# A change to a kernel

A Trainium2 kernel in raw Bass. Each change is traced through the code before it is run; then its result is given, and at the end why.

## The inputs

From the reference program:

~~~python
D_MODEL = 1024
BATCH = 1
SEQ = 512
DEPTH = 1
N_HEADS = 8
HEAD_DIM = 64
ATT_WIDTH = N_HEADS * HEAD_DIM
PATTERNS = ((128, 1), (512, 4), (2048, 16))
SSM_GROUPS = 16
SSM_GROUP_CH = 16
SSM_WIDTH = SSM_GROUPS * SSM_GROUP_CH
SSM_STATE = 64
D_FF = 2048
CONV_W = 3
IN_WIDTH = 3 * ATT_WIDTH + SSM_WIDTH + 2 * D_MODEL
EPS = 1e-6
NEG_INF = -1e30
DEPTH_2 = 2
MIX_WIDTH = D_MODEL
ATTN_HEADS = 8
ATTN_HEAD_DIM = 64
ATTN_DIM = ATTN_HEADS * ATTN_HEAD_DIM
CONV_DIM = D_MODEL // 4
CONV_WIDTH = 3
POOL_WINDOWS = (2, 4, 8, 16)
N_POOL_GROUPS = len(POOL_WINDOWS)
POOL_DIM = D_MODEL // 4
POOL_GD = POOL_DIM // N_POOL_GROUPS
D_FF_2 = 2816
Q_BLOCK = 128
RMS_EPS = 1e-6
SPLIT_SIZES = (ATTN_DIM, ATTN_DIM, ATTN_DIM, CONV_DIM, CONV_DIM, CONV_DIM, POOL_DIM)
IN_PROJ_WIDTH = sum(SPLIT_SIZES)
SPLIT_POINTS = tuple(int(v) for v in np.cumsum(SPLIT_SIZES)[:-1])
_drawn_inputs = setup_inputs
def setup_inputs(seed=0):
    out = dict(first_inputs(seed))
    for name, value in second_inputs(seed + 1).items():
        if name != "x":
            out[name + "_2"] = value
    return out
def setup_inputs(seed=0):
    import zlib
    import numpy as np
    out = dict(_drawn_inputs(seed))
    spreads = {}
    factors = {'g_mix': 8.0,
     'b_gate': 8.0,
     'a_re': 64.0,
     'a_im': 60.408,
     'log_dt': 64.0,
     'b_re': 64.0,
     'b_im': 64.0,
     'c_re': 64.0,
     'c_im': 64.0,
     'b_glu': 8.0,
     'g_ffn': 6.137,
     'b_conv': 8.0}
    for name, (base, spread) in spreads.items():
        noise = np.random.default_rng([zlib.crc32(name.encode()), seed]).standard_normal(out[name].shape)
        drawn = base * np.exp(spread * noise) if base else spread * noise
        out[name] = __import__('jax').numpy.asarray(drawn.astype(out[name].dtype))
    for name, factor in factors.items():
        out[name] = (out[name] * factor).astype(out[name].dtype)
    return out
~~~

## The kernel

This version passes the check below. Parts that the changes do not touch are left out, as marked.

~~~python
from collections import namedtuple
from contextlib import ExitStack
import concourse.bass as bass
from concourse import mybir
F32 = mybir.dt.float32
F32R = mybir.dt.float32r
ALU = mybir.AluOpType
ACT = mybir.ActivationFunctionType
P = 128
T = 512
D = 1024
DC = D // P
EPS = 1e-6
HEADS, HD = 8, 64
HEAD_PAIRS = HEADS // 2
TB = T // P
ATT_SCALE = HD ** -0.5
LAYERS = 2
# ... lines 19 to 23 left out
HALF2 = 11
# ... lines 25 to 57 left out
NORMS = 3 * LAYERS + 1
# ... lines 59 to 74 left out
def program(nc, d):
    ctx = ExitStack()
    with ctx:
# ... lines 78 to 88 left out
        h_hi = sb("h_hi", [P, HALF2, T], F32R)
        h_lo = sb("h_lo", [P, HALF2 + 1, T], F32R)
# ... lines 91 to 118 left out
        f_sq, gf_sq, f_acc, cross, cross_acc, gf_acc = (slot(n) for n in range(6))
# ... lines 120 to 171 left out
        banks = [ctx.enter_context(nc.psum_tensor(n, [P, T], F32)) for n in
                 ("unit_bank0", "unit_bank1", "stat_bank", "score0", "score1", "mix0", "mix1", "out_bank")]
        unit_bank, stat_bank, score, mix, out_bank = banks[0:2], banks[2], banks[3:5], banks[5:7], banks[7]
        square_sum, gf_sum, cross_sum = out_bank[:, 0:TB], mix[0][:, 0:TB], mix[0][:, TB:2 * TB]
        root_u = mix[0][:, 3 * TB:4 * TB]
        f_run, gf_run, cross_run = score[0][:], score[1][:], mix[0][:]
        first_f_run, first_gf_run = mix[0][:], mix[1][:]
        z_bank = banks[3:7]
        halves = (slice(0, T // 2), slice(T // 2, T))
        half_bank, half_rows = (unit_bank[1], unit_bank[0]), (stat_bank, mix[0])
        sum_bank = (mix[1], *score, unit_bank[0])
        root_last = out_bank[:, TB:2 * TB]
# ... lines 184 to 189 stand in the diff
        cols_loaded, masks_loaded = sem("cols_loaded"), sem("masks_loaded")
        ada_loaded = [sem(f"ada_loaded{i}") for i in range(DC)]
        second_loaded = [sem(f"second_loaded{i}") for i in range(DC)]
        third_loaded = sem("third_loaded")
        x0_sums, x0_root, x0_inverse, x0_spread = (
# ... lines 195 to 212 left out
        unit_done = sem("unit_done")
        taken = [sem(f"taken{i}") for i in range(2)]
# ... lines 215 to 223 left out
        fsq_ready = sem("fsq_ready")
        fsq_added = sem("fsq_added")
# ... lines 226 to 259 left out
        vec_step, act_step = sem("vec_step"), sem("act_step")
# ... lines 261 to 267 left out
        def tab(name, a=0, b=None):
            at, n = TABS[name]
            return tabs[:, at + a:at + (n if b is None else b)]
# ... lines 271 to 276 left out
        def ffn2(l, s, half=0):
# ... lines 278 to 289 left out
        def _(sp_eng):
# ... lines 291 to 296 left out
            def load_pairs(p0, w, first, pairs):
                n = w.shape[2]
                with e.Fori(0, pairs) as i:
# ... lines 300 to 420 left out
            for c in (*POOL_SUMS, DC - 1):
                if c in POOL_SUMS:
                    e.wait_ge(x_summed, DC + POOL_SUMS.index(c) + 1)
                else:
                    e.wait_ge(x_ready, DC * (NORMS - 1) + 1)
# ... lines 426 to 428 left out
        def _(e):
# ... lines 430 to 480 left out
            e.sem_inc(turn_ready, 1)
# ... lines 482 to 538 left out
        def _(e):
            def unit(p, s, hi, lo, ks, bank=None, first=0, before=None, signal=True, free=1, begin=True, end=True):
                bank = unit_bank[s] if bank is None else bank
                if signal is True or signal == "first":
                    e.wait_ge(lo_ready, 2 * p + s + 1)
                    e.wait_ge(taken[s], p + free)
                for n, k in enumerate(ks):
                    if before:
                        before(n)
                    wh = w_hi[:, s, (first + n) * P:(first + n + 1) * P]
                    wl = w_lo[:, s, (first + n) * P:(first + n + 1) * P]
                    last = n == len(ks) - 1
                    e.matmul(bank[:], wh, hi(k), start=begin and n == 0, stop=False)
                    e.matmul(bank[:], wh, lo(k), start=False, stop=False)
                    mm = e.matmul(bank[:], wl, hi(k), start=False, stop=end and last)
                if signal is True or signal == "last":
                    mm.then_inc(unit_done, 1)
# ... lines 556 to 559 left out
            def from_h(k):
                return h_hi[:, k, :]
            def from_h_lo(k):
                return h_lo[:, k, :]
            EIGHT = range(DC)
            def in_unit(p, s, free=1):
                unit(p, s, from_u, from_u_lo, EIGHT, free=free)
# ... lines 567 to 573 left out
            def group_rest(s, c, last=False):
                mm = e.matmul(group_bank[s][:], group_weights(s)[0][:, c * P:(c + 1) * P], u_lo[:, c, :], start=False,
                              stop=last)
                if last:
                    mm.then_inc(unit_done, 1)
            def group_low(s, c, last=False):
                mm = e.matmul(group_bank[s][:], group_weights(s)[1][:, c * P:(c + 1) * P], u_hi[:, c, :], start=False,
                              stop=last)
                if last:
                    mm.then_inc(unit_done, 1)
            def keep_warm(n, bank=score[0]):
                for _ in range(n):
                    e.matmul(bank[:, 0:P], tab("ident"), tab("ident"), start=True, stop=True)
            def token_sums(sums, src, first=True, last=True, blocks=range(TB)):
                for b in blocks:
                    mm = e.matmul(sums[:, b:b + 1], src[:, b * P:(b + 1) * P], tab("ones", 0, 1),
                                  start=first and b == 0, stop=last and b == TB - 1)
# ... lines 591 to 596 left out
            def spread(n, inv, bank):
                e.wait_ge(inverse_ready, n)
                for b in range(TB):
                    mm = e.matmul(bank[:, b * P:(b + 1) * P], inv[:, b:b + 1].broadcast_to([P, P]), tab("ident"),
                                  start=True, stop=True)
                mm.then_inc(spread_ready, 1)
            def third_high(p, c):
# ... lines 604 to 606 left out
                for w in (w_hi, w_lo):
                    e.matmul(unit_bank[0][:], w[:, 0, c * P:(c + 1) * P], u_hi[:, c, :],
                             start=c == 0 and w is w_hi, stop=False)
            def third_rest(p, early):
                for c in range(early):
                    e.matmul(unit_bank[0][:], w_hi[:, 0, c * P:(c + 1) * P], u_lo[:, c, :], start=False, stop=False)
                unit(p, 0, from_u, from_u_lo, range(early, DC), first=early, signal="last", begin=False)
            def first_units(q, inserts={}):
# ... lines 615 to 625 left out
                for c in EIGHT:
                    e.wait_ge(uhi_ready, DC * (1 + q) + c + 1)
                    for w in (first_hi, first_lo):
                        for s in range(2):
                            e.matmul(score[s][:], w[:, s, c * P:(c + 1) * P], u_hi[:, c, :],
                                     start=c == 0 and w is first_hi, stop=False)
# ... lines 632 to 636 left out
            def last_unit(r, p, n_k):
                def half_products(hf, inserts):
                    bank, cs = half_bank[hf], halves[hf]
# ... lines 640 to 644 left out
                    for k in range(n_k):
# ... lines 646 to 648 left out
                        e.matmul(bank[:, cs], wh, h_hi[:, k, cs], start=k == 0, stop=False)
                        e.matmul(bank[:, cs], wh, h_lo[:, k, cs], start=False, stop=False)
                        mm = e.matmul(bank[:, cs], wl, h_hi[:, k, cs], start=False, stop=k == n_k - 1)
# ... lines 652 to 657 left out
                def sums_of_rest(hf):
                    e.wait_ge(fsq_added, (DC - 1) * (r + 1))
                    sums(hf, f_acc, True)
                def sums_of_last(hf):
                    e.wait_ge(half_squared, hf + 1)
                    sums(hf, gf_sq, False).then_inc(half_summed, 1)
# ... lines 664 to 686 left out
            def first_norm():
# ... lines 688 to 691 left out
                first_units(FIRST_OF_NORM, {3: sums, 4: lambda: spread(1, inv_f, stat_bank),
                                            6: lambda: spread(2, inv_u, mix[1])})
            def norm(r, p):
                e.wait_ge(fsq_added, (DC - 1) * (r + 1))
                token_sums(square_sum, f_acc, last=False)
                keep_warm(3)
                e.wait_ge(fsq_ready, 2 * DC * r + 2 * (DC - 1) + 1)
                token_sums(square_sum, f_sq, first=False).then_inc(sums_ready, 1)
# ... lines 700 to 703 left out
                if r:
                    mm = token_sums(cross_sum, cross_acc)
                mm.then_inc(cross_sums, 1)
                keep_warm(4)
                first_units(FIRST_OF_NORM + r, {0: lambda: third_high(p, 0), 1: lambda: third_high(p, 1),
                                                6: lambda: spread(2 * r + 2, inv_u, out_bank)})
# ... lines 710 to 719 stand in the diff
                for i in range(TB):
                    mm = e.transpose(out_bank[:, i * P:(i + 1) * P], vT_st[:, i * P:(i + 1) * P], tab("ident"))
                mm.then_inc(done, 1)
            def mixer2(l):
                pm = mix2(l)
# ... lines 725 to 734 left out
                def head_pair(j):
# ... lines 736 to 757 left out
                    unit(pm + 2 * j + 1, 1, from_u, from_u_lo, range(DC // 2), signal="first", end=False)
# ... lines 759 to 761 left out
                    unit(pm + 2 * j + 1, 1, from_u, from_u_lo, range(DC // 2, DC), first=DC // 2, signal="last", begin=False)
# ... lines 763 to 782 left out
                with e.Fori(0, DC // 2) as i:
                    unit(pm + MIX2_IN + i, 0, from_h, from_h_lo, EIGHT,
                         before=cat_chunk)
                    unit(pm + MIX2_IN + i, 1, from_h, from_h_lo, EIGHT)
# ... lines 787 to 793 left out
            def turn_ada(m, bank, blocks):
                e.wait_ge(row_ready, m + 1)
                for b in range(blocks):
                    mm = e.transpose(bank[:, b * P:(b + 1) * P], ada_row[m][:, b * P:(b + 1) * P], tab("ident"))
                mm.then_inc(mod_turned, 1)
            def sum_rows(bank):
                e.wait_ge(ada_added, 6 * DC)
                for q in range(4):
                    mm = e.matmul(bank[32 * q:32 * q + 32, :], tab("ones", 0, 32), shift_sum[:, q * T:(q + 1) * T],
                                  start=True, stop=True)
                mm.then_inc(ada_used, 1)
            def reduce_ada(bank, added, src, n):
                e.wait_ge(ada_added, added)
                for c in range(n):
                    mm = e.matmul(bank[:, c:c + 1], src[:, c * P:(c + 1) * P], tab("ones", 0, 1), start=True,
# ... lines 809 to 811 left out
            for _ in range(8):
                e.matmul(mix[1][:], cols[:, 0:P], cols[:, 0:T], start=True, stop=True)
# ... lines 814 to 833 left out
            def both(product, c, ready=None, last=False):
                if ready is not None:
                    e.wait_ge(ready, c + 1)
                for s in range(2):
                    product(s, c, last) if last else product(s, c)
# ... lines 839 to 876 left out
            def inputs():
                e.wait_ge(B_ready, 4)
                e.wait_ge(us_chunked, 16 * 4 * STRIDE)
                for n, bank in enumerate((*score, *mix)):
                    for m in range(4):
                        i = 4 * (n % 2) + m
                        mm = e.matmul(bank[:, m * P:(m + 1) * P], B_turn[:, n // 2, i, :], us_chunk[:, i, :],
                                      start=True, stop=True)
                    mm.then_inc(bu_done, 1)
            def within_stride(n):
# ... lines 887 to 889 left out
                for m in range(4):
                    for part in range(2):
                        mm = e.matmul(stat_bank[0:32, m * P:(m + 1) * P], B_grown[:, part, 4 * n + m, 0, :],
                                      C_grown[:, part, 4 * n + m, 0:STRIDE, :].rearrange("p m c -> p (m c)"),
                                      start=part == 0, stop=part == 1)
                mm.then_inc(k_done, 1)
            def outputs(n):
# ... lines 897 to 900 left out
                for m in range(4):
                    i, at = 4 * n + m, m * P
                    e.matmul(stat_bank[:, at:at + P], within[:, i, :], us_chunk[:, i, :], start=True, stop=False)
                    for part in range(2):
                        mm = e.matmul(stat_bank[:, at + 1:at + P],
                                      C_grown[:, part, i, 1:STRIDE + 1, :].rearrange("p m c -> p (m c)"),
                                      states[:, part, i, 0:CHUNKS - 1], start=False, stop=part == 1)
# ... lines 908 to 918 left out
            def turn_probs(j, n):
# ... lines 920 to 923 left out
                for i in range(b + 1):
                    mm = e.transpose(mix[h][:, i * P:(i + 1) * P], nsc[:, h, i * P:(i + 1) * P], tab("ident"))
# ... lines 926 to 978 left out
            for c in EIGHT:
                p, s = MERGE1 + c // 2, c % 2
                unit(p, s, lambda k: h_hi[:, 5 + k, :], lambda k: h_lo[:, 4 + k, :], range(2),
                     bank=score[s], signal="first")
                unit(p, s, lambda k: h_hi[:, 7 + k, :], lambda k: h_lo[:, k, :], range(4), first=2,
                     signal="last")
            for c in EIGHT:
                unit(OUT1 + c // 2, c % 2, from_u, from_u_lo, EIGHT,
# ... lines 987 to 991 left out
            token_sums(square_sum, x_acc, last=False)
# ... lines 993 to 1001 left out
            for half in range(2):
                p0 = FFN1 + half * FFN1_HALF
                if half == 0:
                    unit(p0 + 1, 0, from_u, from_u_lo, EIGHT)
                    in_unit(p0 + 1, 1)
                with e.Fori(2 - 2 * half, HALF1) as i:
# ... lines 1008 to 1011 left out
                down(p0 + HALF1, HALF1 * half, HALF1)
            first_norm()
            for l in range(LAYERS):
                for s_ffn in range(2):
                    k_norm = 2 * s_ffn
                    for half in range(2):
                        p0 = ffn2(l, s_ffn, half)
                        if half == 0:
                            if l == 0 and s_ffn == 0:
                                unit(p0 + 1, 0, from_u, from_u_lo, EIGHT)
                            in_unit(p0 + 1, 1)
                        with e.Fori(2 - 2 * half, HALF2) as i:
                            in_unit(p0 + i, 0)
# ... lines 1025 to 1031 stand in the diff
                        last_unit(r, p, HALF2)
                    else:
                        norm(r, (ffn2(l + 1, 0) if s_ffn else mix2(l)) + 1)
                    if s_ffn == 0:
                        mixer2(l)
        @block.scalar
        def _(e):
# ... lines 1039 to 1041 left out
            def refill(p, s, n=D):
                if not isinstance(p, int) or p > 0:
                    e.wait_ge(unit_done, 2 * p + s - 1)
# ... lines 1045 to 1047 left out
            def square(q, c):
                if c >= 2:
                    e.wait_ge(sq_used, DC * q + c - 1)
                e.activation(sq[:, c % 2, :], x[:, c, :], ACT.Square).then_inc(sq_ready, 1)
            def token_root(out, src):
                e.activation(out, src, ACT.Sqrt, bias=eps[:], scale=1.0 / D).then_inc(root_ready, 1)
            def f_squares(p, s, part, c, g):
                e.wait_ge(taken[s], p + 2)
                settled()
                fc = part[:, bass.ds(c, 1), :].rearrange("p a t -> p (a t)")
                e.activation(f_sq, fc, ACT.Square).then_inc(fsq_ready, 1)
                if g is not None:
                    e.activation(gf_sq, fc, ACT.Square, scale=g(c)).then_inc(fsq_ready, 1)
# ... lines 1061 to 1063 left out
            def norm(r, p, part, g):
                ahead = r < NORMS - 1
                g = g if ahead else None
                def pair(i):
                    for s in range(2):
                        refill(p + i + 1, s, D if r in (2, 5) or r == 0 else RING)
                        f_squares(p + i, s, part, 2 * i + s, g)
                with e.Fori(0, DC // 2 - 2) as i:
# ... lines 1072 to 1079 left out
                f_squares(p, 0, part, DC - 2, g)
                if not ahead:
                    for hf, cs in enumerate(halves):
                        e.wait_ge(half_taken, hf + 1)
                        e.activation(gf_sq[:, cs], part[:, DC - 1, cs], ACT.Square).then_inc(half_squared, 1)
                        at = slice(2 * hf, 2 * hf + 2)
                        e.wait_ge(half_summed, hf + 1)
                        e.activation(root_last[:, at], square_sum[:, at], ACT.Sqrt, bias=eps[:],
                                     scale=1.0 / D).then_inc(half_root, 1)
# ... lines 1089 to 1091 left out
                        e.dma_start(d["out"][c][:, halves[1]], x[:, c, halves[1]]).then_inc(out_stored, 16)
                    for n, c in enumerate(PE_SUMS):
                        e.wait_ge(x_joined, n + 1)
                        e.activation(x[:, c, halves[1]], sum_bank[n][:, halves[1]], ACT.Copy).then_inc(x_copied, 1)
                        if n:
# ... lines 1097 to 1103 stand in the diff
                    e.wait_ge(x_ready, DC * r + c + 1)
                    gain = col("norm_g", 2 * r * DC + c)
                    e.activation(u_hi[:, c, :], x[:, c, :], ACT.Identity, scale=gain).then_inc(uhi_ready, 1)
                    if c == 0:
                        e.wait_ge(cross_sums, r + 1)
                        n = 2 * TB if r else TB
                        e.activation(totals[:, 0:n], mix[0][:, 0:n], ACT.Copy).then_inc(totals_ready, 1)
                    if c < DC - 2:
                        e.activation(u_all[:, c, :], x[:, c, :], ACT.Identity, scale=gain).then_inc(u_full, 1)
# ... lines 1113 to 1118 left out
            def first_norm(p):
                def high(p, s, c):
# ... lines 1121 to 1124 left out
                    e.activation(uc, xc, ACT.Identity, scale=final_gain[:, bass.ds(c, 1)]).then_inc(uhi_ready, 1)
                def squares(p, s, c):
                    high(p, s, c)
                    xc = x[:, bass.ds(c, 1), :].rearrange("p a t -> p (a t)")
                    e.activation(f_sq, xc, ACT.Square).then_inc(fsq_ready, 1)
                    e.activation(gf_sq, xc, ACT.Square, scale=col("g_final", c)).then_inc(fsq_ready, 1)
# ... lines 1131 to 1134 left out
                with e.Fori(0, DC // 2 - 2) as i:
# ... lines 1136 to 1151 left out
                e.activation(rstd[:], mix[1][:], ACT.Copy).then_inc(rstd_ready, 1)
# ... lines 1153 to 1168 left out
            for c in range(DC):
                e.activation(x_sq[:, c, :], x[:, c, :], ACT.Square).then_inc(x_squared, 1)
# ... lines 1171 to 1174 left out
            e.activation(root_x, score[1][:, 0:TB], ACT.Sqrt, bias=eps[:], scale=1.0 / D).then_inc(x0_root, 1)
# ... lines 1176 to 1188 left out
            for s in range(2):
                e.wait_ge(unit_done, s + 1)
                e.activation(us[:, s, :].rearrange("p (s k) -> p s k", s=STRIDE),
                             unit_bank[s].rearrange("p (k s) -> p s k", s=STRIDE), ACT.Copy).then_inc(taken[s], 1)
            def stage_q(bank):
                e.activation(q_st, bank[:], ACT.Copy, scale=-ATT_SCALE).then_inc(taken[0], 1)
            refill(in_pair(0, 1), 0)
            stage_q(group_bank[2])
            for n, bank in enumerate((score[0], *mix, out_bank)):
                e.wait_ge(B_turned, n + 1)
                e.activation(slot(12 + n), bank[:], ACT.Copy).then_inc(B_ready, 1)
            def gate(s, g):
                settled()
                e.activation(gates[:, bass.ds(g, 1), :].rearrange("p a t -> p (a t)"), unit_bank[s][:],
# ... lines 1203 to 1206 left out
            def heads(j):
                def exps(n):
                    b, h = divmod(n, 2)
                    W = (b + 1) * P
                    e.wait_ge(s_biased, 8 * j + n + 1)
                    e.activation(nsc[:, h, 0:W], nsc[:, h, 0:W], ACT.Exp, bias=stat[:, n:n + 1],
                                 scale=-1.0).then_inc(p_ready, 1)
                def divide(n):
                    b, h = divmod(n, 2)
                    W = (b + 1) * P
                    e.wait_ge(p_weighted, 8 * j + n + 1)
                    e.activation(nsc[:, h, 0:W], nsc[:, h, 0:W], ACT.Identity,
                                 scale=stat[:, 16 + n:17 + n]).then_inc(p_scaled, 1)
                last = j == HEAD_PAIRS - 1
                refill(in_pair(j, 1), 1)
                e.activation(k_st, unit_bank[1][:], ACT.Copy).then_inc(taken[1], 1)
                refill(in_pair(j, 2), 0)
                e.activation(vT_st, unit_bank[0][:], ACT.Copy).then_inc(taken[0], 1)
                if j:
                    take_out(j - 1)
                else:
                    for n, bank in enumerate((*score, *mix)):
                        e.wait_ge(bu_done, n + 1)
                        e.activation(f[:, n, :], bank[:], ACT.Copy).then_inc(bu_ready, 1)
                for n, (p, s) in enumerate(((2, 1), (3, 0), (3, 1), (4, 0))):
                    refill(in_pair(j, p), s)
                    if n < 3 or last:
                        gate(s if n < 3 else 0, 3 * j + n)
                    else:
                        e.wait_ge(s_done, 8 * j + 8)
                        stage_q(unit_bank[0])
# ... lines 1238 to 1241 left out
                    if last and n in (1, 2):
# ... lines 1243 to 1283 left out
            def squares_along(q, p0, refills):
# ... lines 1285 to 1294 left out
                for hf, cs in enumerate(halves):
# ... lines 1296 to 1299 left out
                    e.activation(sq[:, (DC - 1) % 2, cs], x[:, DC - 1, cs], ACT.Square).then_inc(x_half_squared, 1)
# ... lines 1301 to 1304 left out
            e.activation(root_f, square_sum, ACT.Sqrt, bias=eps[:], scale=1.0 / D).then_inc(x1_root, 1)
# ... lines 1306 to 1314 left out
            for half in range(2):
                p0 = FFN1 + half * FFN1_HALF
                def hidden1(i, first=False):
# ... lines 1318 to 1322 left out
                    else:
                        e.wait_ge(unit_done, 2 * (p0 + i) + 1)
# ... lines 1325 to 1346 left out
            for l in range(LAYERS):
                for s_ffn in range(2):
                    e.preload_act_table_set("silu_and_others")
                    r = 3 * l + 2 * s_ffn + 1
                    for half in range(2):
                        p0 = ffn2(l, s_ffn, half)
                        h0 = 16 + 44 * l + 22 * s_ffn + HALF2 * half
                        def hidden(i, n, ahead=True):
# ... lines 1355 to 1362 left out
                            e.wait_ge(hidden_ready, h0 - 16 + i + 1)
# ... lines 1364 to 1389 left out
                    for j in range(HEAD_PAIRS):
                        J = HEAD_PAIRS * l + j
                        def size(h, n):
                            b = WIDEST_FIRST[n]
                            W = (b + 1) * P
                            e.wait_ge(z_done, 8 * J + TB * h + n + 1)
                            e.activation(softp[:, b, 0:W], z_bank[b][:, 0:W], ACT.Abs).then_inc(act_step, 1)
                        def shrunk(h, n, step):
# ... lines 1398 to 1400 left out
                            e.activation(az, az, ACT.Exp, scale=-1.0).then_inc(act_step, 1)
# ... lines 1402 to 1441 left out
                    for m in range(2):
                        e.wait_ge(pool_done, 2 * l + m + 1)
                        settled()
                        e.activation(h_hi[:, 6 + m, :], score[m][:], ACT.Identity,
                                     scale=col("pool_scale", 2 * l + m)).then_inc(phi_ready, 1)
# ... lines 1447 to 1450 left out
        def _(e):
# ... lines 1452 to 1455 left out
            def passed():
                e.sem_inc(vec_passed, 1)
            def flat(ap):
                return ap.rearrange("p a t -> p (a t)")
            for free in (*taken, o_taken, o2_taken):
                e.sem_inc(free, 1)
# ... lines 1462 to 1468 left out
            e.sem_inc(prep_ready, 1)
# ... lines 1470 to 1556 left out
            def add_ada(k, loaded, added, src, halves, total):
# ... lines 1558 to 1560 left out
                for q, bank in enumerate(halves):
                    w = src[:, q * T:(q + 1) * T]
                    out = total[:, q * T:(q + 1) * T] if k == DC - 1 else bank[:]
                    if k:
                        e.scalar_tensor_tensor(out, w, c_act[:, k:k + 1], bank[:], ALU.mult, ALU.add).then_inc(ada_added, 1)
# ... lines 1566 to 1578 left out
            def take_half(half):
# ... lines 1580 to 1587 left out
                e.sem_inc(mod_ready, 1)
# ... lines 1589 to 1607 left out
            e.sem_inc(B_padded, 1)
# ... lines 1609 to 1671 left out
            def heads(j):
                def score_bias(n):
                    b, h = divmod(n, 2)
                    W = (b + 1) * P
# ... lines 1676 to 1679 left out
                def weigh(n):
                    b, h = divmod(n, 2)
                    W = (b + 1) * P
# ... lines 1683 to 1686 left out
                def take_probs(n):
# ... lines 1688 to 1691 left out
                    e.tensor_copy(pT(h, b).rearrange("p i t -> p (i t)"), mix[h][:, 0:(b + 1) * P]).then_inc(
# ... lines 1693 to 1702 left out
                for n in range(0, 2 * TB, 2):
# ... lines 1704 to 1715 left out
                    if n >= 4 and j == 0:
                        grow(C_grown, STRIDE + 1, per_state("c_re"), per_state("c_im"), True, (n // 2 - 2,), (4, 6))
                        if n == 6:
                            e.sem_inc(C_ready, 1)
# ... lines 1720 to 1751 left out
            for i in range(DC // 2):
                for s in range(2):
# ... lines 1754 to 1757 left out
                    e.wait_ge(unit_done, 2 * p + s + 1)
                    step(e.tensor_tensor(stat_bank[:], score[s][:], g_ssm, ALU.mult))
                    e.tensor_tensor(slot(25), unit_bank[s][:], g_att, ALU.mult).then_inc(taken[s], 1)
                    e.wait_ge(taken[s], p + 2)
                    e.tensor_tensor(out_bank[:], stat_bank[:], slot(25), ALU.add).then_inc(merged_ready, 1)
                    add_ada(c, 32, 0, ada_gate[:, c % 4, :], mix, gate_sum)
# ... lines 1764 to 1767 left out
            def take_update(p, s, c, gate):
                xc = flat(x[:, bass.ds(c, 1), :])
                e.wait_ge(unit_done, 2 * p + s + 1)
                e.scalar_tensor_tensor(xc, unit_bank[s][:], mod[:, bass.ds(gate + c, 1)], xc, ALU.mult,
                                       ALU.add).then_inc(taken[s], 1)
            def last_update(p, gate):
                c = DC - 1
                e.wait_ge(unit_done, 2 * p + 2)
                for cs, done in zip(halves, (x_half_taken, taken[1])):
                    e.scalar_tensor_tensor(x[:, c, cs], unit_bank[1][:, cs], mod[:, gate + c:gate + c + 1], x[:, c, cs],
                                           ALU.mult, ALU.add).then_inc(done, 1)
            step(e.memset(stat_bank[:], 0.0))
            for k in range(DC):
                add_ada(k, 64, 2 * DC, ada_shift[k % 3], (*score, *mix), shift_sum)
                if k:
# ... lines 1783 to 1785 left out
                    e.sem_inc(sq_used, 1)
# ... lines 1787 to 1789 left out
            def gated_update(p0, gate):
                with e.Fori(0, DC // 2) as i:
# ... lines 1792 to 1797 left out
            e.sem_inc(mod_ready, 1)
# ... lines 1799 to 1809 left out
            e.sem_inc(prep_ready, 1)
            for half in range(2):
                p0 = FFN1 + half * FFN1_HALF
                def hidden1(i, first=False):
# ... lines 1814 to 1829 left out
                    else:
                        e.wait_ge(unit_done, 2 * (p0 + i) + 2)
                        e.tensor_tensor(ffn_h, unit_bank[1][:], ffn_s, ALU.mult).then_inc(taken[1], 1)
# ... lines 1833 to 1837 left out
                if half == 0:
                    for i in range(1, HALF1):
                        for k in range(2 * i - 2, 2 * i if i <= DC // 2 else 2 * i - 2):
                            add_ada(k, 80, 6 * DC, ada_gate[:, k % 4, :], mix, gate2_sum)
# ... lines 1842 to 1844 left out
                else:
                    with e.Fori(0, HALF1) as i:
# ... lines 1847 to 1849 left out
            def last_halves(g):
# ... lines 1851 to 1859 left out
                def scale(hf, c, out, done):
# ... lines 1861 to 1866 left out
                for c in range(DC):
# ... lines 1868 to 1871 left out
                    scale(0, c, f[:, c, halves[0]], f_scaled)
                e.wait_ge(half_spread, 2)
                for c in range(DC - 1):
                    scale(1, c, f[:, c, halves[1]], f_scaled if c in POOL_SUMS else t_ready)
                c, cs = DC - 1, halves[1]
                step(e.scalar_tensor_tensor(unit_bank[1][:, cs], f[:, c, cs], g(c), half_rows[1][:, cs], ALU.mult,
                                            ALU.mult))
                e.tensor_tensor(x[:, c, cs], unit_bank[1][:, cs], x[:, c, cs], ALU.add).then_inc(x_ready, 1)
            def norm(r, p, take, part, g, update):
                ahead, crossed = r < NORMS - 1, 0 < r < NORMS - 1
                e.wait_ge(unit_done, 2 * p + 1)
# ... lines 1883 to 1885 left out
                if crossed:
                    e.memset(cross_run, 0.0)
# ... lines 1888 to 1890 left out
                def add_gf(c, out):
                    e.wait_ge(fsq_ready, 2 * (DC * r + c) + 2)
                    step(e.tensor_tensor(out, gf_run, gf_sq, ALU.add))
                def cross_of(c, fc):
                    settled()
                    step(e.scalar_tensor_tensor(cross, row(x, c), g(c), fc, ALU.mult, ALU.mult))
                def add_cross(out):
# ... lines 1898 to 1907 stand in the diff
                    if crossed:
                        add_cross(cross_acc if ahead_of_last == 1 else cross_run)
                    if ahead_of_last == 1:
                        return
                    e.wait_ge(fsq_ready, 2 * DC * r + (2 if ahead else 1) * c + 1)
                    step(e.tensor_tensor(f_acc if ahead_of_last == 2 else f_run, f_run, f_sq, ALU.add))
                    if ahead:
                        add_gf(c, gf_run)
                    e.sem_inc(fsq_added, 1)
                with e.Fori(0, DC // 2 - 1) as i:
                    turn = step.enter(i, 2 * ((2 if crossed else 0) + 1 + ahead))
                    for s in range(2):
                        chunk(p + i, s, 2 * i + s)
                step.at = turn + (DC // 2 - 1) * 2 * ((2 if crossed else 0) + 1 + ahead)
                p = p + DC // 2 - 1
                chunk(p, 0, DC - 2, 2)
                if not ahead:
                    last_halves(g)
                    return
                chunk(p, 1, DC - 1, 1)
                e.wait_ge(root_ready, 2 * r + 1)
                e.reciprocal(inv_f, root_f).then_inc(inverse_ready, 1)
                add_gf(DC - 1, gf_acc)
                e.sem_inc(cross_ready, 1)
                e.wait_ge(spread_ready, 2 * r + 1)
                for c in range(DC):
                    update(c)
                    if c == 5:
                        e.wait_ge(root_ready, 2 * r + 2)
                        e.reciprocal(inv_u, root_u).then_inc(inverse_ready, 1)
# ... lines 1938 to 1942 left out
            def take_x(p, s, c):
                xc = flat(x[:, bass.ds(c, 1), :])
                e.scalar_tensor_tensor(xc, unit_bank[s][:], mod[:, bass.ds(40 + c, 1)], xc, ALU.mult,
                                       ALU.add).then_inc(taken[s], 1)
            def take_f(p, s, c):
                fc = flat(f[:, bass.ds(c, 1), :])
                e.tensor_tensor(fc, unit_bank[s][:], fc, ALU.add).then_inc(taken[s], 1)
            def take_new(p, s, c):
                settled()
                e.tensor_copy(flat(f[:, bass.ds(c, 1), :]), unit_bank[s][:]).then_inc(taken[s], 1)
            def first_norm(p):
                e.wait_ge(unit_done, 2 * p + 1)
# ... lines 1955 to 1957 left out
                def chunk(p, s, c, own=True, final=False):
                    e.wait_ge(unit_done, 2 * p + s + 1)
# ... lines 1960 to 1965 left out
                    e.wait_ge(fsq_ready, 2 * c + 1)
                    step(e.tensor_tensor(f_acc if final else first_f_run, first_f_run, f_sq, ALU.add))
                    e.wait_ge(fsq_ready, 2 * c + 2)
                    step(e.tensor_tensor(gf_acc if final else first_gf_run, first_gf_run, gf_sq, ALU.add))
                    e.sem_inc(cross_ready if final else fsq_added, 1)
                with e.Fori(0, DC // 2 - 1) as i:
# ... lines 1972 to 1992 left out
            def post_norm(g):
                def update(c):
                    step(e.scalar_tensor_tensor(scaled_bank[c % 2][:], f[:, c, :], g(c), stat_bank[:], ALU.mult,
                                                ALU.mult))
                    e.tensor_tensor(x[:, c, :], scaled_bank[c % 2][:], x[:, c, :], ALU.add).then_inc(x_ready, 1)
# ... lines 1998 to 2008 stand in the diff
                        p0 = ffn2(l, s_ffn, half)
                        h0 = 16 + 44 * l + 22 * s_ffn + HALF2 * half
                        def hidden(i, first=False):
                            p, banks = p0 + i, score if first else unit_bank
                            done, at = (first_done, 2 * (FIRST_OF_NORM + r - 1)) if first else (unit_done, 2 * p)
# ... lines 2014 to 2019 left out
                            e.wait_ge(silu_ready, h0 + i + 1)
# ... lines 2021 to 2025 left out
                            e.wait_ge(hhi_ready, h0 + i + 1)
                            e.tensor_tensor(flat(h_lo[:, bass.ds(i, 1), :]), ffn_h,
                                            as32(flat(h_hi[:, bass.ds(i, 1), :])), ALU.subtract).then_inc(h_ready, 1)
                        if half == 0:
                            hidden(0, True)
# ... lines 2031 to 2037 stand in the diff
                    pm, r = mix2(l), 3 * l + 2
                    A, B = padded[:, 0, :], padded[:, 1, :]
                    Z = 16
                    lower, upper = slice(0, 64), slice(64, P)
# ... lines 2042 to 2063 left out
                    def take(p, s, out):
                        e.wait_ge(unit_done, 2 * p + s + 1)
                        e.tensor_tensor(out, unit_bank[s][:], rstd[:], ALU.mult).then_inc(taken[s], 1)
                    def take_q(j):
                        p = pm + 2 * j
                        e.wait_ge(unit_done, 2 * p + 1)
                        e.scalar_tensor_tensor(q_st, unit_bank[0][:], ATT_SCALE, rstd[:], ALU.mult,
# ... lines 2071 to 2074 left out
                    def head_pair(j):
                        J = HEAD_PAIRS * l + j
                        last = j == HEAD_PAIRS - 1
# ... lines 2078 to 2083 left out
                        def sum_kept(h, n):
# ... lines 2085 to 2087 left out
                            down = kept[:, b, 0:W][:, ::-1]
                            e.tensor_tensor_scan(down, carry[:, T - W:T][:, ::-1], down, 1e30, ALU.mult,
# ... lines 2090 to 2111 left out
                        def take_k():
                            take(pm + 2 * j + 2, 1, f[:, HEAD_PAIRS + 1, :] if last else k_st)
# ... lines 2114 to 2116 left out
                        take(pm + 2 * j + 1, 1, f[:, j, :])
# ... lines 2118 to 2121 left out
                        if last:
                            take(pm + 2 * j + 2, 0, f[:, HEAD_PAIRS, :])
# ... lines 2124 to 2127 left out
                        if last:
                            convolve(0)
                        take(pm + 2 * j + 3, 0, f[:, HEAD_PAIRS + 2, :] if last else vT_st)
                        if last:
# ... lines 2132 to 2139 left out
                    take(pm + 1, 0, vT_st)
# ... lines 2141 to 2146 left out
                    take(pm + 2 * HEAD_PAIRS + 1, 1, f[:, HEAD_PAIRS + 3, :])
# ... lines 2148 to 2159 left out
                    norm(r, pm + MIX2_IN, take_new, f, post_gain(r), post_norm(post_gain(r)))
# ... lines 2161 to 2245 left out
~~~

## The check

Each version is built for the chip and then run in the instruction-level simulator with its race detector on. The run must end, and the outputs must be finite and agree with the reference within bounds. A version can fail by a data race, a semaphore race, a deadlock, NaN or inf, wrong values, a read of memory that it has not written, or a refusal by the build. The simulator fills memory that was never written with NaN and refuses most reads of bytes that still belong to an earlier tile. The race detector takes semaphore waits and drains, with what follows from them, as order. Queue order serves between TensorE's matmuls and transposes, except in the row-tile case below; on another engine it does not order a compute instruction's write after an earlier compute instruction's read, whatever the distance. It also counts as data races, when nothing orders them, two engines on one PSUM bank and 32-partition quadrant, reads included; two matmuls from different row tiles of one tiling mode into one bank and quadrant; and two Pool instructions in which different Q7 cores both read or both write the same 16 partitions, the cores being counted from each operand's start partition. A wait on an engine's compute instruction covers its earlier compute instructions. Most reads of SBUF or PSUM bytes last written under another tensor's name are refused, padding included.

## Change 1, to the kernel above

~~~diff
--- before.py
+++ after.py
@@ -184,6 +184,9 @@
         carry = stat_bank
         x_ux = mix
         group_bank = (*unit_bank, score[1])
+        joined_bank = mix[1]
+        def last_bank(r):
+            return unit_bank[1] if r % 3 == 2 else joined_bank
         scaled_bank = (mix[1], unit_bank[1])
         consts_loaded = sem("consts_loaded")
         x_loaded = sem("x_loaded")
@@ -710,10 +713,15 @@
                 third_rest(p, THIRD_EARLY)
             def h_chunk(h0):
                 return lambda c: e.wait_ge(h_ready, h0 + c + 1)
-            def down(p0, h0, n_k, pairs=DC // 2):
-                with e.Fori(0, pairs) as i:
+            def down(p0, h0, n_k, pairs=DC // 2, joined=None):
+                looped = pairs if joined is None else pairs - 1
+                with e.Fori(0, looped) as i:
                     unit(p0 + i, 0, from_h, from_h_lo, range(n_k), before=h_chunk(h0))
                     unit(p0 + i, 1, from_h, from_h_lo, range(n_k))
+                if joined is not None:
+                    p = p0 + looped
+                    unit(p, 0, from_h, from_h_lo, range(n_k))
+                    unit(p, 1, from_h, from_h_lo, range(n_k), bank=joined_bank, begin=joined == 0, end=joined == 1)
             def turn_v(free, free_at, src_sem, src_at, done):
                 e.wait_ge(free, free_at)
                 e.wait_ge(src_sem, src_at)
@@ -1025,7 +1033,8 @@
                             in_unit(p0 + i, 1)
                         r = 3 * l + k_norm + 1
                         last = r == NORMS - 1 and half == 1
-                        down(p0 + HALF2, 16 + 44 * l + 22 * s_ffn + HALF2 * half, HALF2, DC // 2 - last)
+                        down(p0 + HALF2, 16 + 44 * l + 22 * s_ffn + HALF2 * half, HALF2, DC // 2 - last,
+                             half if r < NORMS - 1 else None)
                     if last:
                         p = p0 + HALF2 + DC // 2 - 1
                         unit(p, 0, from_h, from_h_lo, range(HALF2))
@@ -1097,7 +1106,10 @@
                             store(n - 1)
                     store(len(PE_SUMS) - 1)
                     return
-                f_squares(p, 1, part, DC - 1, g)
+                e.wait_ge(unit_done, 2 * p + 2)
+                e.wait_ge(fsq_added, (DC - 1) * (r + 1))
+                e.activation(f_sq, last_bank(r)[:], ACT.Square).then_inc(fsq_ready, 1)
+                e.activation(gf_sq, last_bank(r)[:], ACT.Square, scale=g(DC - 1)).then_inc(fsq_ready, 1)
                 e.wait_ge(sums_ready, r + 1)
                 token_root(root_f, square_sum)
                 for c in range(DC):
@@ -1898,10 +1910,14 @@
                     step(e.tensor_tensor(out, cross_run, cross, ALU.add))
                 def chunk(p, s, c, ahead_of_last=0):
                     e.wait_ge(unit_done, 2 * p + s + 1)
-                    direct = crossed and take is take_new and ahead_of_last != 1
+                    bank = last_bank(r) if ahead_of_last == 1 else unit_bank[s]
+                    direct = crossed and (take is take_new or ahead_of_last == 1)
                     if direct:
-                        cross_of(c, unit_bank[s][:])
-                    take(p, s, c)
+                        cross_of(c, bank[:])
+                    if ahead_of_last == 1:
+                        e.tensor_copy(f[:, c, :], bank[:]).then_inc(taken[s], 1)
+                    else:
+                        take(p, s, c)
                     if crossed and not direct:
                         e.wait_ge(taken[s], p + 2)
                         cross_of(c, row(f, c))
@@ -1998,11 +2014,17 @@
                 return update
             first_norm(p0 + HALF1)
             for l in range(LAYERS):
-                def f_out(p0):
-                    with e.Fori(0, DC // 2) as i:
+                def f_out(p0, joined):
+                    with e.Fori(0, DC // 2 - joined) as i:
                         for s in range(2):
                             e.wait_ge(unit_done, 2 * (p0 + i) + s + 1)
                             take_new(p0 + i, s, 2 * i + s)
+                    if joined:
+                        p = p0 + DC // 2 - 1
+                        e.wait_ge(unit_done, 2 * p + 1)
+                        take_new(p, 0, DC - 2)
+                        e.wait_ge(unit_done, 2 * p + 2)
+                        e.sem_inc(taken[1], 1)
                 for s_ffn in range(2):
                     r = 3 * l + 2 * s_ffn + 1
                     for half in range(2):
@@ -2031,7 +2053,7 @@
                         with e.Fori(1 - half, HALF2) as i:
                             hidden(i)
                         if half == 0:
-                            f_out(p0 + HALF2)
+                            f_out(p0 + HALF2, r < NORMS - 1)
                     norm(r, p0 + HALF2, take_f, f, post_gain(r), post_norm(post_gain(r)))
                     if s_ffn:
                         continue
~~~

### Trace

1. The hunks in order.
- Hunk 1 names `joined_bank = mix[1]` and `last_bank(r)`: `unit_bank[1]` for r = 2, 5, otherwise `mix[1]`.
- Hunk 2 (TensorE `down`) peels the last pair out of the loop. Its s = 1 unit goes to `mix[1]` with `begin=joined == 0`, `end=joined == 1`. Semaphores: `lo_ready`, `taken`, `unit_done`.
- Hunk 3 passes `joined = half` for r < 6, else `None`.
- Hunk 4 (ScalarE `norm`) replaces `f_squares(p, 1, ...)` by waits on `unit_done` and `fsq_added`, then two `Square` reads of `last_bank(r)` into `f_sq` and `gf_sq`.
- Hunk 5 (VectorE `chunk`) makes the last chunk read `last_bank(r)` for `cross_of` and for a copy into `f[:, 7, :]`, which increments `taken[1]`.
- Hunks 6 and 7 (VectorE `f_out`) skip the copy of chunk 7 in half 0 and increment `taken[1]` by `sem_inc`.

2. Which r is touched. `NORMS` = 3·2+1 = 7. The FFN norms are r = 3l + 2·s_ffn + 1, giving 1, 3, 4, 6, and the mixer norms are r = 2, 5. So r = 1, 3, 4 are joined. For r = 6 `joined` is `None` and `f_out(..., False)` loops over all 4 pairs as before. The first norm met with the new code is r = 1.

3. TensorE counts. With `pairs` = 4 and `joined` = 0, `looped` = 3. Trips i = 0, 1, 2 run units (p0+i, 0) and (p0+i, 1), then p = p0+3 runs both. There are still eight `unit_done` increments in the same order, and the waits `lo_ready >= 2p+s+1` and `taken[s] >= p+1` are unchanged. The peeled s = 0 unit drops `before=h_chunk(h0)`. Does it read `h_hi` early? Trip i = 0 already ran `e.wait_ge(h_ready, h0 + c + 1)` for c = 0..10 on the same engine, so all 11 chunks are in place.

4. Accumulation in `mix[1]` across the halves. Half 0 opens the group with `start=True` at n = 0 and never stops it. Half 1 adds with `start=False`. The Trainium skill, PSUM — Partial Sum Buffer, states that a first matmul clears the written-bits of its whole bank, so another `start=True` into `mix[1]` between the halves would break the sum. In the printed TensorE code between them, `in_unit` uses `unit_bank` and `down` uses `unit_bank` and `mix[1]` only. In the printed VectorE `norm`, `cross_run` is `mix[0]` and `f_run`, `gf_run` are `score[0]`, `score[1]`. The memsets at lines 1883 to 1885 are left out. On the printed lines the sum survives, and the plain copy in hunk 5 replaces `take_f`'s add with the right value.

5. Earlier users of `mix[1]` before the half 0 write. For r = 1, ScalarE read `mix[1]` into `rstd` in `first_norm`. For later r, `post_norm` used `scaled_bank[0]` = `mix[1]` for even c, with `x_ready` incremented after the last read. TensorE's joined unit follows waits on `h_ready`, which VectorE increments later in its own stream, so VectorE's reads are covered. The tie between `rstd_ready` and VectorE's `hidden` is in lines which are left out.

6. `taken[1]` count in `f_out`. Three loop trips give three increments, and `e.sem_inc(taken[1], 1)` after `e.wait_ge(unit_done, 2 * p + 2)` gives the fourth. The total is still four per half. The `sem_inc` is a sequencer step and can run while earlier copies are in flight. The previous `taken[1]` increment (p0+2, s = 1) is nevertheless complete: TensorE's unit (p0+3, 1) needed `taken[1] >= p + 1`, and `unit_done >= 2p+2` follows that unit. The increments are therefore ordered and no wait is ambiguous. `unit_bank[1]` holds nothing unread at that point, so its release is sound.

7. The wait removed on ScalarE. The old `f_squares(p, 1, ...)` began with `e.wait_ge(taken[s], p + 2)` and `settled()`. That placed ScalarE after VectorE's take of chunk 7, and ScalarE then read SBUF `f`. The new code waits on `unit_done >= 2p+2` and `fsq_added >= 7(r+1)`, which is 14 for r = 1.

8. Reuse of `f_sq` and `gf_sq`. `fsq_added` rises once per chunk for c = 0..6, and chunk 7 returns early at `if ahead_of_last == 1: return`. The value 14 is reached at the end of `chunk(p, 0, DC - 2, 2)`, after the `step(...)` adds that read `f_sq` and `gf_sq`. The body of `step` is left out. If it waits for completion, the overwrite is ordered. The `fsq_ready` count stays at 2 per chunk, so TensorE's wait `2·8·1 + 14 + 1` = 31 is met by the first new `Square`.

9. Who reads `mix[1]` after `unit_done >= 2p+2`, r = 1? On VectorE the stream runs `e.sem_inc(fsq_added, 1)` to reach 14, then passes `if not ahead`, and enters `chunk(p, 1, DC - 1, 1)`. There it waits `unit_done >= 2p+2`. `crossed` is 0 < 1 < 6, true, so `direct` is true. It runs `cross_of(7, mix[1][:])`, then `e.tensor_copy(f[:, c, :], bank[:])`, both reading all 128 partitions and 512 columns. On ScalarE the same two semaphore values release `e.activation(f_sq, last_bank(r)[:], ACT.Square)` and the `gf_sq` square, also over the whole bank.

10. Does anything order the two engines on that bank? ScalarE's two waits are both met by events that come before VectorE's reads in VectorE's stream, so they do not put ScalarE after those reads. ScalarE no longer waits on `taken[1]`. In the other direction, VectorE's chunk 7 returns before any `fsq_ready` wait. Its next waits on ScalarE are `root_ready >= 2r+1` and `fsq_ready >= 32` in `add_gf`, both after its bank reads. The `settled()` inside `cross_of` has its body left out. It takes no arguments and also runs in chunks where ScalarE has no bank access, so the printed lines give it no tie to the new squares. The Trainium skill, PSUM — Partial Sum Buffer, states that a ScalarE read and a VectorE read on one bank and quadrant collide, reads against reads included. The check counts this pairing as a data race. The two reads are unordered on all four quadrants of `mix1`.

11. Remaining places. For r = 2 and 5 the same unordered pair falls on `unit_bank[1]`, later in the run. `taken[1]` there now frees `unit_bank[1]` without covering ScalarE's reads, though TensorE's wait on `fsq_ready` covers the first square. The operands are legal: each VectorE instruction has one PSUM input, ScalarE may read PSUM, and no space is added. No cycle appears, since `fsq_added` = 14 does not depend on the new squares.

12. Weighing. Counts, accumulation flags and liveness close on the printed lines (steps 3, 4, 6, 8). The fault of steps 9 and 10 is a missing order that exists on every schedule. It is first met at norm r = 1 on `mix[1]`, where ScalarE's `Square` and VectorE's `scalar_tensor_tensor` and copy read one PSUM bank. The forecast is a data race reported as a PSUM bank conflict.

Verdict before the run: it fails with a data race (chance of passing: 5 in 100).

### Result

The version failed with a data race.

~~~text
PsumBankConflict: PSUM bank conflict (core 0): DVE READ(mix1) and the earlier Activation READ(mix1) both use PSUM bank 6, partitions 0-31, and nothing orders them: the earlier instruction is Activation instruction #473 and engine DVE is only synchronized with Activation instructions through #472.
Prior Instruction I-9568 : ACT Activation wait:S[fsq_added]>=14 out=[dt.float32@arena_set:[[13312, 128], [1, 512]]] in=[dt.float32@mix1_set:[[512, 128], [1, 512]], 0, 1, 0] func=ActivationFunctionType.Square  update:S[fsq_ready]++1
Current Instruction I-12948 : DVE TensorScalarPtr wait:S[consts_loaded]>=16 out=[dt.float32@arena_set+1536:[[13312, 128], [1, 512]]] in=[dt.float32@x_set+3584:[[4096, 128], [1, 512]], dt.float32@half_g_set+15:[[96, 128], [1, 1]], dt.float32@mix1_set:[[512, 128], [1, 512]]] op0=AluOpType.mult reverse0=False op1=AluOpType.mult reverse1=False apply_transpose=False is_tensor_scalar_addr=False is_scalar_tensor_tensor=True is_tensor_tensor_scan=False negate_second_output=False  update:S[vec_step]++1
~~~

## Trying a fix

Steps 9 and 10 found it: `mix1` is bank 6, Activation #473 (I-9568) is the first new `Square`, and DVE I-12948 is `cross_of`. VectorE must wait for both squares before its reads; this keeps the early squares, and `taken[1]` then covers ScalarE for r = 2, 5 too.

~~~diff
--- before.py
+++ after.py
@@ -1913,4 +1913,6 @@
                     bank = last_bank(r) if ahead_of_last == 1 else unit_bank[s]
                     direct = crossed and (take is take_new or ahead_of_last == 1)
+                    if ahead_of_last == 1:
+                        e.wait_ge(fsq_ready, 2 * (DC * r + c) + 2)
                     if direct:
                         cross_of(c, bank[:])
~~~

At r = 1 the wait asks for 32, the count after both squares, so ScalarE's bank reads precede VectorE's. The squares need only `unit_done` and `fsq_added` = 14, both reached earlier, so no cycle forms. The same count is already awaited in `add_gf`. No space is added. The remaining risk is a second fault hidden behind the first, likely around the sum held in `mix[1]` or left-out uses of that bank. Chance of passing: 83 in 100.

The patched version passed the check.

The run confirms that one VectorE wait removes the race for r = 1 and, by the same line, for r = 2, 3, 4 and 5; the patched version was not run on a chip. The patch cures the fault. It gives up the overlap of `cross_of` and the last copy with the two squares, but both squares still read the bank directly and the joined sum stays. The second fault that the forecast feared did not show.

## Why change 1 failed

The rule that decides the case comes from the check and from the Trainium skill, PSUM — Partial Sum Buffer: two engines on one bank and quadrant need an order, reads included. In the passing kernel ScalarE squared the SBUF copy after `e.wait_ge(taken[s], p + 2)`, so only VectorE read the bank.

On a chip the results could be wrong (not run): that page reports status 1004 and wrong read data when such reads overlap.

The trace in hindsight. The forecast before the first run was right, and steps 9 and 10 decided it.

Step 10 left `settled()` open; the message shows that it gave no order here. Steps 4, 5 and 8 rested on left-out lines (memsets, `rstd_ready`, `step`). The patched version keeps the joined accumulation and the `fsq_added` wait and passes, which settles them for the simulator only. Step 11's second place, the same pair on `unit_bank[1]` at r = 2, 5, was not reached by the failing run; the patched version orders it with the same wait.

To carry over. When a consumer is moved from an SBUF copy to the PSUM bank itself, list every engine that reads or writes that bank and find, for each two accesses by different engines that share a quadrant, an order that follows from semaphore waits or drains, directly or through other engines. A shared wait on the producer's semaphore does not order two readers.
